# A change to a kernel

A Trainium2 kernel in raw Bass. Each change is traced through the code before it is run; then its result is given, and at the end why.

## The inputs

From the reference program:

~~~python
D_MODEL = 1024
BATCH = 1
SEQ = 256
DEPTH = 2
CHUNK = 64
N_META = 16
BLOCK = 128
N_MIXERS = 3
HEAD_DIM = 64
N_HEADS = D_MODEL // HEAD_DIM
N_KV_HEADS = 4
KV_GROUP = N_HEADS // N_KV_HEADS
KV_DIM = N_KV_HEADS * HEAD_DIM
WINDOW = 128
WINDOW_CHUNKS = WINDOW // CHUNK
ROPE_THETA = 10000.0
D_LRU = D_MODEL
LRU_BLOCK = 256
N_LRU_BLOCKS = D_LRU // LRU_BLOCK
CONV_WIDTH = 4
LRU_C = 8.0
D_FF = 2816
RMS_EPS = 1e-6
N_SB = len(range(0, DEPTH, N_MIXERS))
N_SWA = len(range(1, DEPTH, N_MIXERS))
N_LRU = len(range(2, DEPTH, N_MIXERS))
kernel_name = "hybrid_chunk_causal_sb_swa_rglru_macaron"
_drawn_inputs = setup_inputs
def setup_inputs(seed: int = 0) -> dict:
    key = jax.random.key(seed)
    ks = jax.random.split(key, 20)
    def nrm(k, shape, fan_in):
        return jax.random.normal(k, shape, jnp.float32) * fan_in ** -0.5
    u = jax.random.uniform(ks[18], (N_LRU, D_LRU), jnp.float32, minval=0.9, maxval=0.999)
    a_base = u ** (1.0 / LRU_C)
    lru_lambda = jnp.log(a_base) - jnp.log1p(-a_base)
    return {
        "x": jax.random.normal(ks[0], (BATCH, SEQ, D_MODEL), jnp.float32),
        "meta_tokens": jax.random.normal(ks[1], (N_META, D_MODEL), jnp.float32),
        "norm_g": 1.0 + 0.05 * jax.random.normal(ks[2], (DEPTH, 6, D_MODEL), jnp.float32),
        "ffn_w_gate": nrm(ks[3], (DEPTH, 2, D_MODEL, D_FF), D_MODEL),
        "ffn_w_up": nrm(ks[4], (DEPTH, 2, D_MODEL, D_FF), D_MODEL),
        "ffn_w_down": nrm(ks[5], (DEPTH, 2, D_FF, D_MODEL), D_FF),
        "sb_w_in": nrm(ks[6], (N_SB, D_MODEL, 3 * D_MODEL), D_MODEL),
        "sb_w_out": nrm(ks[7], (N_SB, D_MODEL, D_MODEL), D_MODEL),
        "swa_w_in": nrm(ks[8], (N_SWA, D_MODEL, D_MODEL + 2 * KV_DIM), D_MODEL),
        "swa_sinks": 0.5 * jax.random.normal(ks[9], (N_SWA, N_HEADS), jnp.float32),
        "swa_w_out": nrm(ks[10], (N_SWA, D_MODEL, D_MODEL), D_MODEL),
        "lru_w_in": nrm(ks[11], (N_LRU, D_MODEL, 2 * D_LRU), D_MODEL),
        "lru_conv_w": nrm(ks[12], (N_LRU, CONV_WIDTH, D_LRU), CONV_WIDTH),
        "lru_conv_b": 0.01 * jax.random.normal(ks[13], (N_LRU, D_LRU), jnp.float32),
        "lru_w_a": nrm(ks[14], (N_LRU, N_LRU_BLOCKS, LRU_BLOCK, LRU_BLOCK), LRU_BLOCK),
        "lru_b_a": 0.01 * jax.random.normal(ks[15], (N_LRU, D_LRU), jnp.float32),
        "lru_w_x": nrm(ks[16], (N_LRU, N_LRU_BLOCKS, LRU_BLOCK, LRU_BLOCK), LRU_BLOCK),
        "lru_b_x": 0.01 * jax.random.normal(ks[17], (N_LRU, D_LRU), jnp.float32),
        "lru_lambda": lru_lambda,
        "lru_w_out": nrm(ks[19], (N_LRU, D_LRU, D_MODEL), D_LRU),
    }
def setup_inputs(seed=0):
    import zlib
    import numpy as np
    out = dict(_drawn_inputs(seed))
    spreads = {}
    factors = {'swa_sinks': 8.0}
    for name, (base, spread) in spreads.items():
        noise = np.random.default_rng([zlib.crc32(name.encode()), seed]).standard_normal(out[name].shape)
        drawn = base * np.exp(spread * noise) if base else spread * noise
        out[name] = __import__('jax').numpy.asarray(drawn.astype(out[name].dtype))
    for name, factor in factors.items():
        out[name] = (out[name] * factor).astype(out[name].dtype)
    return out
~~~

## The kernel

This version passes the check below. Parts that the changes do not touch are left out, as marked.

~~~python
from contextlib import ExitStack
import numpy as np
import concourse.bass as bass
from concourse import mybir
P = 128
D = 1024
KT = D // P
SEQ = 256
META = 16
L = META + SEQ
DEPTH = 2
FF = 2816
HD = 64
NH = D // HD
# ... lines 15 to 27 left out
SB_COL = [16, 288, 0]
SB_W = 432
SB_PAD = P - 16
PAIRS = NH // 2
# ... lines 32 to 36 left out
Z_BANK, C_BANK, O_BANK = 2, 4, 6
# ... lines 38 to 61 left out
SW_OUT = [(6, 0), (6, 1), (7, 0), (7, 1), (5, 0), (5, 1), (0, 0), (1, 0)]
# ... lines 63 to 66 left out
for _n, _w in (("ident", P), ("ones", P), ("mask_sb", SB_W), ("tri", P), ("mask_sw", SW_W),
# ... lines 68 to 98 left out
def out_tile(ps, t, d):
    if t.kind == "swa":
        bank, half = SW_OUT[d]
        return ps[:, bank, 256 * half:256 * half + 256]
# ... lines 103 to 129 left out
def build(nc, first_in, x_in, gains_in, sinks_in, row_in, panels_in, const_in, out):
    ctx = ExitStack()
    with ctx:
# ... lines 133 to 136 left out
        ps = ctx.enter_context(nc.psum_tensor("ps", [P, 8, 512], F32))
# ... lines 138 to 145 left out
        with ExitStack() as under:
            sp_hi = under.enter_context(nc.sbuf_tensor("sp_hi", [P, 2, 2, SB_W], F32R))
# ... lines 148 to 175 left out
        with ExitStack() as over:
# ... lines 177 to 180 left out
            z = mix_sb("z", [P, 2, 2, SB_PAD + SB_W])
            with ExitStack() as under:
                sp_lo = under.enter_context(nc.sbuf_tensor("sp_lo", [P, 2, 2, SB_W], F32R))
            sp = mix_sb("sp", [P, 2, 2, SB_W])
# ... lines 185 to 210 left out
        e = sq[:].rearrange("p a b -> p (a b)")[:, 0:4 * SB_W].rearrange("p (r a n) -> p r a n", r=2, a=2)
# ... lines 212 to 245 left out
        panel_done = sem("panel_done")
# ... lines 247 to 279 left out
        tile_drained = sem("tile_drained")
        vb_turned = sem("vb_turned")
        vb_saved_a = sem("vb_saved_a")
        vb_saved_d = sem("vb_saved_d")
# ... lines 284 to 291 left out
        z_ready = sem("z_ready")
# ... lines 293 to 300 left out
        d_ready = sem("d_ready")
# ... lines 302 to 304 left out
        ol_ready = sem("ol_ready")
# ... lines 306 to 372 left out
        def _(pool):
            nc.gpsimd.memset(post_ln[:], 0.0).then_inc(warm_zero, 1)
            pool.wait_ge(tile_drained, 1)
            for r in range(2):
                nc.gpsimd.memset(w[:, r, :, 0:SB_PAD], 0.0).then_inc(pad_zero, 1)
# ... lines 378 to 412 left out
        def _(a):
# ... lines 414 to 463 left out
            for t in SUBS:
                def scale_x():
                    nc.scalar.activation(xg[:], xT[:, 0, :], ACT.Copy,
                                         scale=gains[:, SUBS[t.u + 1].pre:SUBS[t.u + 1].pre + 1]).then_inc(xg_ready, 1)
                if t.kind == "ffn":
                    base = pairs_before[t.u]
                    def in_step(i, it):
                        conv_hi(t.g0 + i + 4, it)
                        j = i // 2
                        if i % 2 == 0:
                            a.wait_ge(gate_ready, base + j + 1 + 2 * it)
                            nc.scalar.activation(act[:, j % 2, :, t.t_in:L], act[:, j % 2, :, t.t_in:L],
                                                 ACT.Silu).then_inc(silu_ready, 1)
                        else:
                            a.wait_ge(h_ready, base + j + 1 + 2 * it)
                            nc.scalar.copy(h_hi[:, bass.ds(2 * j + 4 * it, 2), t.t_in:L],
                                           hid[:, j % 2, :, t.t_in:L]).then_inc(hh_ready, 1)
                    steps(a, 22, in_step)
                elif t.kind == "sb":
                    def soft(p):
                        r = p % 2
                        a.wait_ge(z_ready, p + 1)
                        if p >= 2:
                            a.wait_ge(c_done, p - 1)
                        nc.scalar.activation(e[:, r], z[:, r, :, SB_PAD:], ACT.Abs).then_inc(e_abs, 1)
                        a.wait_ge(e_abs, p + 1)
                        nc.scalar.activation(e[:, r], e[:, r], ACT.Exp, scale=-1.0).then_inc(e_exp, 1)
                        a.wait_ge(e_exp, p + 1)
                        nc.scalar.activation(e[:, r], e[:, r], ACT.Ln, bias=1.0).then_inc(e_ln, 1)
                    def sp_high(p):
                        a.wait_ge(sp_ready, p + 1)
                        nc.scalar.copy(sp_hi[:, p % 2], sp[:, p % 2]).then_inc(sph_ready, 1)
                    def weights(p):
                        a.wait_ge(d_ready, p + 1)
                        nc.scalar.activation(w[:, p % 2, :, SB_PAD:], w[:, p % 2, :, SB_PAD:], ACT.Exp)\
                            .then_inc(w_ready, 1)
                    def o_high(p):
                        a.wait_ge(o_done, 2 * p + 2)
                        nc.scalar.copy(o_hi[:, p, :], ps[:, O_BANK + p % 2, 0:L]).then_inc(oh_ready, 1)
# ... lines 503 to 509 stand in the diff
                    hi_halves(0, 2)
                    for n, name in enumerate(("tri", "ones")):
                        nc.scalar.copy(sums_w[:, n, :], cst(name)).then_inc(sums_w_ready, 1)
                    a.wait_ge(pad_zero, 2)
                    for st in range(SB_TILES + SB_FILL):
                        at = {st - SB_AT[g]: g for g in range(GROUPS)}
                        n0 = 2 + sum(sum(row) for row in SB_HI[:st])
                        ahead, between, behind = SB_HI[st]
                        if 4 in at:
                            o_high(2 * at[4])
                            o_high(2 * at[4] + 1)
                        hi_halves(n0, ahead)
                        if 1 in at:
                            save_v(at[1])
                        for k in (1, 2):
                            if k in at:
                                sp_high(2 * at[k] + k - 1)
                        for k in (0, 1):
                            if k in at:
                                soft(2 * at[k] + k)
                        hi_halves(n0 + ahead, between)
                        for k in (2, 3):
                            if k in at:
                                weights(2 * at[k] + k - 2)
                        hi_halves(n0 + ahead + between, behind)
                else:
                    def hi_halves(n0, n):
                        for i in range(n0, n0 + n):
                            hi_half(t.g0 + 4 + i // 2, i % 2)
                    def save_p(p):
                        for half in range(2):
                            a.wait_ge(pt_done, 2 * p + half + 1)
                            if p >= 2:
                                a.wait_ge(sw_o, p - 1)
                            nc.scalar.copy(p_t[:, p % 2, half], ps[:, 2 + half, 0:SW_TILES_T * P]).then_inc(pt_saved, 1)
# ... lines 545 to 561 left out
                    for st in range(SW_SLOTS + 1):
                        if 0 <= st - 4 < PAIRS:
# ... lines 564 to 578 left out
                        if 1 <= st - 2 < PAIRS:
                            exps(st - 2)
                        if 0 <= st - 4 < PAIRS:
# ... lines 582 to 591 left out
                elif t.kind == "sb":
# ... lines 593 to 651 left out
        def _(v):
# ... lines 653 to 709 left out
            for t in SUBS:
# ... lines 711 to 714 left out
                        j = i // 2
                        b0 = BANK_IN[i % 4][0]
                        v.wait_ge(panel_done, t.g0 + i + 1 + 4 * it)
                        if i % 2 == 0:
                            nc.vector.tensor_tensor(act[:, j % 2, :, t0:L], ps[:, b0:b0 + 2, t0:L],
                                                    spread(rms_inv, 2, t0), ALU.mult).then_inc(gate_ready, 1)
                            conv_lo(t.g0 + i + 4, it)
                        else:
                            v.wait_ge(silu_ready, base + j + 1 + 2 * it)
                            nc.vector.tensor_tensor(hid[:, j % 2, :, t0:L], act[:, j % 2, :, t0:L],
                                                    ps[:, b0:b0 + 2, t0:L], ALU.mult).then_inc(h_ready, 1)
                            conv_lo(t.g0 + i + 4, it)
                            v.wait_ge(hh_ready, base + j + 1 + 2 * it)
                            nc.vector.tensor_tensor(h_lo[:, bass.ds(2 * j + 4 * it, 2), t0:L],
                                                    hid[:, j % 2, :, t0:L],
                                                    h_hi[:, bass.ds(2 * j + 4 * it, 2), t0:L].bitcast(F32),
                                                    ALU.subtract).then_inc(hl_ready, 1)
                            v.wait_ge(hl_ready, base + j + 1 + 2 * it)
                    steps(v, 22, in_step)
                if t.kind == "sb":
                    v.wait_ge(const_in_sem, 16)
                    def drain_head(i):
                        b0, r0 = BANK_IN[i][0], KT * i
                        v.wait_ge(panel_done, t.g0 + i + 1)
                        nc.vector.tensor_tensor(qkv[:, r0:r0 + 2, :], ps[:, b0:b0 + 2, 0:L],
                                                spread(rms_inv, 2, 0), ALU.mult).then_inc(tile_drained, 1)
                    def drain_tile(n):
                        i, c = 3 + n // 2, n % 2
                        if c == 0:
                            v.wait_ge(tile_done, n // 2 + 1)
                        else:
                            v.wait_ge(panel_done, t.g0 + i + 1)
                        nc.vector.tensor_tensor(qkv[:, KT * (i % 3) + 2 * (i // 3) + c, :], ps[:, c, 0:L],
                                                rms_inv[:], ALU.mult).then_inc(tile_drained, 1)
                    mask = cst("mask_sb").unsqueeze(1).broadcast_to([P, 2, SB_W])
                    def logits(p):
# ... lines 751 to 757 stand in the diff
                        v.wait_ge(e_ln, p + 1)
                        if p >= 2:
                            v.wait_ge(c_done, p - 1)
                        nc.vector.scalar_tensor_tensor(out=sp[:, p % 2], in0=z[:, p % 2, :, SB_PAD:], scalar=0.0,
                                                       in1=e[:, p % 2], op0=ALU.max,
                                                       op1=ALU.add).then_inc(sp_ready, 1)
                    def sp_low(p):
                        v.wait_ge(sph_ready, p + 1)
                        nc.vector.tensor_tensor(sp_lo[:, p % 2], sp[:, p % 2], sp_hi[:, p % 2].bitcast(F32),
                                                ALU.subtract).then_inc(spl_ready, 1)
                    def log_weights(p):
                        r = p % 2
                        v.wait_ge(c_done, p + 1)
                        if p >= 2:
                            v.wait_ge(o_done, 2 * p - 2)
                        nc.vector.tensor_tensor(main_cols(w[:, r]), main_cols(z[:, r]), sums_p, ALU.subtract)
                        c0, c1 = SB_PAD + 144, SB_PAD + 288
                        nc.vector.tensor_tensor(w[:, r, :, c0:c1], z[:, r, :, c0:c1], sums_q[:, :, 0:144], ALU.subtract)
                        nc.vector.tensor_tensor(end_cols(w[:, r]), end_cols(z[:, r]),
                                                sums_q[:, :, 144:176].rearrange("p a (s n) -> p a s n", s=2),
                                                ALU.subtract).then_inc(d_ready, 1)
                    def o_low(p):
                        v.wait_ge(oh_ready, p + 1)
                        nc.vector.tensor_tensor(o_lo[:, p, :], ps[:, O_BANK + p % 2, 0:L],
                                                o_hi[:, p, :].bitcast(F32), ALU.subtract).then_inc(ol_ready, 1)
# ... lines 783 to 789 stand in the diff
                    def lo_halves(n0, n):
                        for i in range(n0, n0 + n):
                            lo_half(t.g0 + 4 + i // 2, i % 2)
                    v.wait_ge(pad_zero, 2)
                    for st in range(SB_TILES + SB_FILL):
                        at = {st - SB_AT[g]: g for g in range(GROUPS)}
                        n0 = sum(sum(row) for row in SB_LO[:st])
                        ahead, between, behind = SB_LO[st]
                        if st < SB_TILES:
                            drain_tile(st)
                        for k in (1, 2):
                            if k in at:
                                softplus(2 * at[k] + k - 1)
                        lo_halves(n0, ahead)
                        if 4 in at:
                            o_low(2 * at[4])
                            o_low(2 * at[4] + 1)
                        for k in (0, 1):
                            if k in at:
                                logits(2 * at[k] + k)
                        if 1 in at:
                            save_v(at[1])
                        lo_halves(n0 + ahead, between)
                        for k in (2, 3):
                            if k in at:
                                log_weights(2 * at[k] + k - 2)
                        for k in (1, 2):
                            if k in at:
                                sp_low(2 * at[k] + k - 1)
                        lo_halves(n0 + ahead + between, behind)
                elif t.kind == "swa":
                    v.wait_ge(const_in_sem, 16)
                    def lo_halves(n0, n):
                        for i in range(n0, n0 + n):
                            lo_half(t.g0 + 4 + i // 2, i % 2)
                    def drain_head(i):
# ... lines 826 to 858 left out
                                k0, k1 = SW_COL[c], SW_COL[c] + SW_KEYS[c]
                                nc.vector.tensor_tensor_reduce(
                                    out=s[:, p % 3, half, k0:k1], in0=ps[:, half, k0:k1], in1=cst("mask_sw", P, k0, k1),
                                    scale=-SCALE, scalar=neg_sinks[:, h:h + 1], op0=ALU.add, op1=ALU.min,
                                    accum_out=neg[:, p % 3, half, c:c + 1]).then_inc(neg_ready, 1)
                    def normalise(p):
                        q = p % 3
                        v.wait_ge(snk_exp, 2 * p + 2)
                        v.wait_ge(p_exp, 4 * p + 4)
                        nc.vector.tensor_tensor(den[:, q], tot[:, q], snk[:, q], ALU.add).then_inc(den_ready, 1)
                        v.wait_ge(den_ready, p + 1)
                        nc.vector.reciprocal(inv[:, q], den[:, q]).then_inc(inv_ready, 1)
                        v.wait_ge(inv_ready, p + 1)
                        for half in range(2):
                            for c in range(2):
                                k0, k1 = SW_COL[c], SW_COL[c] + SW_KEYS[c]
                                nc.vector.tensor_scalar(s[:, q, half, k0:k1], s[:, q, half, k0:k1],
                                                        inv[:, q, half, c:c + 1], None, ALU.mult).then_inc(p_ready, 1)
                    def o_low(p):
                        v.wait_ge(oh_ready, 8 + p + 1)
                        nc.vector.tensor_tensor(sw_lo[:, p, :], ps[:, 4, 0:SEQ], sw_hi[:, p, :].bitcast(F32),
                                                ALU.subtract).then_inc(ol_ready, 1)
                    for i in range(3):
                        drain_head(i)
                    v.wait_ge(sinks_landed, 16)
                    nc.vector.tensor_scalar(neg_sinks[:], sinks[:], -1.0, None, ALU.mult).then_inc(sinks_ready, 1)
                    v.wait_ge(sinks_ready, 1)
                    for st in range(SW_SLOTS + 1):
                        n0 = sum(SW_LO[:st])
                        if 0 <= st - 3 < PAIRS:
                            normalise(st - 3)
                        lo_halves(n0, 1)
                        if st < SW_TILES:
                            drain_tile(st)
                        if st == 0:
                            rope(0)
# ... lines 895 to 904 stand in the diff
                elif t.kind == "sb":
                    conv_lo(t.end)
                    conv_lo(t.end + 1)
                    lo_half(t.end + 2, 0)
                if t.u == 5:
                    def weighted(n):
                        v.wait_ge(tok_sq, n + 1)
                        nc.vector.tensor_tensor(gf[:, n, :], ps[:, TOK_BANK + n, :],
                                                gain_row[:, 512 * (n % 2):512 * (n % 2) + 512],
                                                ALU.mult).then_inc(gf_ready, 1)
                    def bias(m):
                        v.wait_ge(tok_sq, 2 * m + 1)
                        nc.vector.scalar_tensor_tensor(out=f_bias[:, m:m + 1], in0=f_ms[:, m, 0:1],
                                                       scalar=t.factor ** -2 / D, in1=eps_tok[:, m:m + 1],
                                                       op0=ALU.mult, op1=ALU.add).then_inc(f_bias_ready, 1)
                    def result(n):
                        v.wait_ge(tok_post, n // 2 + 1)
                        v.wait_ge(gf_ready, n + 1)
                        nc.vector.scalar_tensor_tensor(out=gf[:, n, :], in0=gf[:, n, :],
                                                       scalar=post_tok[:, n // 2:n // 2 + 1], in1=x_tok[:, n, :],
                                                       op0=ALU.mult, op1=ALU.add).then_inc(res_ready, 1)
                    v.wait_ge(xt_sq, 4)
                    nc.vector.tensor_tensor(x_tot[:], x_ms[:, :, 0], x_ms[:, :, 1], ALU.add).then_inc(xt_sum, 1)
                    v.wait_ge(xt_sum, 1)
                    nc.vector.tensor_scalar(eps_tok[:], x_tot[:], t.factor ** -2 * EPS / D, t.factor ** -2 * EPS * EPS,
                                            ALU.mult, ALU.add).then_inc(eps_tok_ready, 1)
                    v.wait_ge(eps_tok_ready, 1)
                    v.wait_ge(row_landed, 16)
                    v.wait_ge(xt_saved, 4)
                    bias(0)
                    weighted(0)
                    weighted(1)
                    result(0)
                    bias(1)
                    weighted(2)
                    result(1)
# ... lines 941 to 1014 left out
        def _(pe):
# ... lines 1016 to 1020 left out
            for t in SUBS:
# ... lines 1022 to 1098 left out
                    for k in range(2, KT - 1):
                        head_high(k)
                        head_low(k)
                    head_end(KT - 1)
                def in_panel(i, it):
                    g = t.g0 + i
                    if i > 3:
                        done, n = (gate_ready, h_ready)[i % 2], pairs_before[t.u] + (i - 4) // 2 + 1
                        pe.wait_ge(done, n + 2 * it)
                    for c in range(2):
                        if i == 3 and c == 1:
                            pe.wait_ge(pre_var, t.u + 1)
                        for k in range(KT):
                            if c == 0 and k in (0, 4):
                                pe.wait_ge(lo_ready, 2 * g + 1 + k // 4 + 8 * it)
                            mm = three(ps[:, BANK_IN[i % 4][c], t0:L], g % SLOTS, 256 * k + P * c,
                                       y_hi[:, k, t0:L], y_lo[:, k, t0:L], k == 0, k == KT - 1)
                    mm.then_inc(panel_done, 1)
                for i in range(head, 3):
                    in_panel(i, 0)
                if t.u == 0:
                    pe.wait_ge(const_in_sem, 16)
                    pe.wait_ge(x_acc, 3)
                    nc.tensor.matmul(ps[:, BANK_PRE, t0:L], cst("ones"), fT[:, 0, t0:L],
                                     start=True, stop=True).then_inc(pre_sum, 1)
                if t.kind == "ffn":
                    in_panel(3, 0)
                    steps(pe, t.n_in - 4, lambda i, it: in_panel(i + 4, it))
                if t.kind == "sb":
                    def in_tile(n):
                        i, c = 3 + n // 2, n % 2
                        g = t.g0 + i
                        pe.wait_ge(lo_ready, 2 * g + 2)
                        pe.wait_ge(tile_drained, 1 if n < 2 else n + 2)
                        for k in range(KT):
                            mm = three(ps[:, c, 0:L], g % SLOTS, 256 * k + P * c, y_hi[:, k, :], y_lo[:, k, :],
# ... lines 1135 to 1158 stand in the diff
                        pe.wait_ge(spl_ready, p + 1)
# ... lines 1160 to 1167 stand in the diff
                            pe.wait_ge(sums_w_ready, 2)
                        n0b = sums_q[:, :, 0:144]
                        ends = sums_q[:, :, 144:176].rearrange("p a (s n) -> p a s n", s=2)
                        later = sums_q.rearrange("p a (s n) -> p a s n", n=16)[:, :, 8::2, :]
                        for i, part in enumerate((high, low)):
                            src = part.rearrange("p a (s n) -> p a s n", n=16)
                            nc.tensor.matmul(sums_p[:, :, 0, :], tri, part[:, :, 16:144], start=(i == 0), stop=(i == 1),
                                             skip_group_check=True)
                            nc.tensor.matmul(sums_p[:, :, 1, :], tri, part[:, :, 288:416], start=False, stop=(i == 1),
                                             skip_group_check=True)
                            nc.tensor.matmul(n0b, tri, part[:, :, 144:288], start=(i == 0), stop=False,
                                             skip_group_check=True)
                            nc.tensor.matmul(n0b, ones, part[:, :, 288:432], start=False, stop=False,
                                             skip_group_check=True)
                            nc.tensor.matmul(ends, tri, src[:, :, 0::26, :], start=False, stop=False,
                                             skip_group_check=True)
                            mm = nc.tensor.matmul(later, ones, part[:, :, 0:16].unsqueeze(2).broadcast_to([P, 2, 2, 16]),
                                                  start=False, stop=(i == 1), skip_group_check=True)
# ... lines 1186 to 1193 stand in the diff
                            for half in range(2):
                                r, h = slice(HD * half, HD * half + HD), 2 * p + half
                                mm = nc.tensor.matmul(ps[r, O_BANK + p % 2, SB_Q0[n] - back:L],
                                                      v_tok[:, n, HD * h:HD * h + HD],
                                                      w[:, p % 2, half, src - back:src + L - SB_Q0[n]],
                                                      start=(n == 0), stop=(n == 2), skip_group_check=True)
                                if n == 2:
                                    mm.then_inc(o_done, 1)
                    def out_column(d, js, first, last):
                        for j in js:
                            g = t.g_out + j
                            for c in range(2):
                                mm = three(ps[:, bank_out(t)[d], 0:L], g % SLOTS, D * c + P * d, o_hi[:, 2 * j + c, :],
                                           o_lo[:, 2 * j + c, :], first and j == 0 and c == 0, last and c == 1)
                        return mm
                    pe.wait_ge(const_in_sem, 16)
                    pe.wait_ge(pre_var, t.u + 1)
                    for st in range(SB_TILES + SB_FILL):
                        if st < SB_TILES:
                            in_tile(st)
                        else:
                            d = st - SB_TILES
                            pe.wait_ge(lo_ready, 2 * (t.g_out + 2) + 2)
                            pe.wait_ge(ol_ready, 6)
                            pe.wait_ge(tile_drained, SB_TILES + 3)
                            if d == 2:
                                pe.wait_ge(z_ready, PAIRS)
                            out_column(d, range(3), True, False)
                        for g in range(GROUPS):
# ... lines 1223 to 1230 stand in the diff
                            elif k == 3:
                                running_sums(2 * g + 1)
                            elif k == 4:
                                values(2 * g)
                                values(2 * g + 1)
                elif t.kind == "swa":
                    def in_tile(n):
                        g, c = t.g0 + 3 + n // 2, n % 2
                        pe.wait_ge(lo_ready, 2 * g + 2)
                        if n == 1:
                            pe.wait_ge(pre_var, t.u + 1)
                        if n >= 2:
                            pe.wait_ge(sw_drained, n + 2)
                        for k in range(KT):
                            mm = three(ps[:, 6 + c, META:L], g % SLOTS, 256 * k + P * c, y_hi[:, k, META:L],
                                       y_lo[:, k, META:L], k == 0, k == KT - 1)
                        mm.then_inc(panel_done if c else sw_tile, 1)
                    def rotate(b):
                        pe.wait_ge(sw_drained, 2 * b + 1)
                        if b >= 2:
                            pe.wait_ge(rs_ready, b)
                        for c in range(2):
                            if b == 0:
                                mm = nc.tensor.matmul(ps[:, c, 0:L], cst("rot"), qkv[:, SW_K + c, :],
                                                      start=True, stop=True)
                            else:
                                mm = nc.tensor.matmul(ps[:, 5, SEQ * c:SEQ * c + SEQ], cst("rot"),
                                                      qkv[:, SW_Q + 2 * b - 2 + c, META:L], start=True, stop=True,
                                                      skip_group_check=True)
                        mm.then_inc(rot_done, 1)
                    def scores(p):
                        kv = p // 2
                        pe.wait_ge(roped, 2 + p // 2)
                        if p == 0:
                            pe.wait_ge(kx_ready, 2)
                        if p >= 1:
                            pe.wait_ge(neg_ready, 4 * p)
                        joined = p >= SW_JOINED
                        if p == SW_JOINED:
                            pe.wait_ge(far_ready, 4)
                        for at, tok, n in [SW_RUNS[0], (SW_COL[1], 0, SW_KEYS[1])] if joined else SW_RUNS:
                            q0 = META if at == 0 else META + P
                            for half in range(2):
                                r = slice(HD * half, HD * half + HD)
                                if joined and at > 0:
                                    keys = (k_far if half == kv % 2 else kx_far)[r, kv // 2]
                                else:
                                    keys = qkv[r, SW_K + kv // 2] if half == kv % 2 else kx[r, kv // 2]
                                mm = nc.tensor.matmul(ps[:, half, at:at + n], qkv[r, SW_Q + p, q0:q0 + P],
                                                      keys[:, tok:tok + n], start=True, stop=True,
                                                      skip_group_check=True)
                        mm.then_inc(s_done, 1)
# ... lines 1283 to 1296 left out
                    def values(p):
                        vc = slice(HD * (p // 2), HD * (p // 2) + HD)
                        pe.wait_ge(pt_saved, 2 * p + 2)
                        if p >= 1:
                            pe.wait_ge(ol_ready, 8 + p)
                        for n, (c, tile) in enumerate(SW_WIN):
                            for half in range(2):
                                r = slice(HD * half, HD * half + HD)
                                mm = nc.tensor.matmul(ps[r, 4, P * c:P * c + P], vt[:, n, vc],
                                                      p_t[:, p % 2, half, P * tile:P * tile + P],
                                                      start=(n % 2 == 0), stop=(n % 2 == 1), skip_group_check=True)
                        mm.then_inc(sw_o, 1)
                    def turn_v():
                        pe.wait_ge(win_ready, 8)
                        for n in range(4):
                            for c in range(2):
                                at = 256 * (n % 2) + P * c
                                mm = nc.tensor.transpose(ps[:, 2 + n // 2, at:at + P], v_win[:, c, n, :], cst("ident"))
                            if n % 2:
                                mm.then_inc(v_turned, 1)
                    def out_unit(j, n):
                        g = t.g_out + j
                        pe.wait_ge(lo_ready, 2 * g + 2)
                        pe.wait_ge(ol_ready, 8 + 2 * j + 2)
                        if j == 0 and n < 2:
                            pe.wait_ge(sw_drained, 8 + n)
                        elif j == 0 and n == 2:
                            pe.wait_ge(rs_ready, 5)
                        elif j == 0:
                            pe.wait_ge(neg_ready, 4 * PAIRS)
                        for d in (2 * n, 2 * n + 1):
                            for c in range(2):
                                opens = j == c == 0 and (d % 2 == 0 or n == 3)
                                mm = three(out_tile(ps, t, d), g % SLOTS, D * c + P * d, sw_hi[:, 2 * j + c, :],
                                           sw_lo[:, 2 * j + c, :], opens, j == 3 and c == 1, shared=n < 3)
                            if j == 3:
                                mm.then_inc(f_done, 1)
                        if j < 3 and n == 3:
                            mm.then_inc(panel_done, 1)
                    pe.wait_ge(const_in_sem, 16)
                    for st in range(SW_SLOTS):
                        if st < SW_TILES:
                            in_tile(st)
                        for unit in SW_FILL.get(st, []):
                            out_unit(*unit)
                        if st == 0:
                            rotate(0)
# ... lines 1344 to 1355 stand in the diff
                        out_unit(*unit)
                    for n in range(4):
                        out_unit(3, n)
                if t.u == 5:
                    def token_three(n, slot, c, hh, hl, first, last):
                        at = D * c + 512 * (n % 2)
                        dst, cols = ps[:, TOK_BANK + n, :], slice(META + P * (n // 2), META + P * (n // 2) + P)
                        nc.tensor.matmul(dst, hh[:, cols], w_lo[:, slot, at:at + 512], start=first, stop=False)
                        nc.tensor.matmul(dst, hh[:, cols], w_hi[:, slot, at:at + 512], start=False, stop=False)
                        return nc.tensor.matmul(dst, hl[:, cols], w_hi[:, slot, at:at + 512], start=False, stop=last)
                    def token_panel(i, first=False):
                        g = t.g_out + i
                        pe.wait_ge(lo_ready, 2 * g + 2)
                        pe.wait_ge(hl_ready, pairs_before[5] + i + 1)
                        for c in range(2):
                            for n in range(4):
                                if first and c == 0 and n % 2 == 0:
                                    pe.wait_ge((gate_ready, h_ready)[n // 2], pairs_before[5] + 10)
                                mm = token_three(n, g % SLOTS, c, h_hi[:, 2 * i + c, :],
                                                 h_lo[:, 2 * i + c, :], first and c == 0, False)
                        mm.then_inc(panel_done, 1)
                    token_panel(0, first=True)
                    pe.wait_ge(gate_ready, pairs_before[5] + 11)
                    pe.wait_ge(h_ready, pairs_before[5] + 11)
                    for n in range(4):
                        for j in range(4):
                            mm = nc.tensor.transpose(ps[:, X_BANK + n, P * j:P * j + P],
                                                     xT[:, 4 * (n % 2) + j, META + P * (n // 2):META + P * (n // 2) + P],
                                                     cst("ident"))
                        mm.then_inc(x_turned, 1)
                    for i in range(1, t.n_out - 1):
                        token_panel(i)
                    i = t.n_out - 1
                    g = t.g_out + i
                    pe.wait_ge(lo_ready, 2 * g + 2)
                    pe.wait_ge(hl_ready, pairs_before[5] + i + 1)
# ... lines 1392 to 1414 left out
                def post_sums():
                    if not stays(t, 0):
                        pe.wait_ge(f_saved, 3 * t.u + 2)
                    for i, (c0, c1) in enumerate(token_halves(t)):
                        bank = bank_half(t)[i]
                        pe.wait_ge(f_sq, 7 * t.u + 5)
                        mm = nc.tensor.matmul(ps[:, bank, c0:c1], cst("ones"), sq[:, 6, c0:c1], start=True, stop=False)
# ... lines 1422 to 1424 left out
                        nc.tensor.matmul(ps[:, bank, c0:c1], cst("ones"), sq[:, 0, c0:c1], start=False, stop=False)
                        pe.wait_ge(f_sq, 7 * t.u + 6 + i)
                        nc.tensor.matmul(ps[:, bank, c0:c1], cst("ones"), sq[:, 7, c0:c1],
# ... lines 1428 to 1431 left out
                if t.kind == "sb":
                    pe.wait_ge(d_ready, PAIRS)
                    for j in range(t.n_out - 1):
                        for d in range(SB_FILL, KT):
                            if j == 0 and d >= KT - 2:
                                pe.wait_ge(ol_ready, d + 1)
# ... lines 1438 to 1443 left out
                elif t.kind == "swa":
# ... lines 1445 to 1449 left out
def constants():
# ... lines 1451 to 1455 left out
    for n in range(3):
# ... lines 1457 to 1459 left out
        part("mask_sb")[:, SB_COL[n]:SB_COL[n] + len(q)] = np.where(seen, 0, HIDDEN)
# ... lines 1461 to 1482 left out
def panels(inputs):
    parts = []
    for t in SUBS:
# ... lines 1486 to 1490 left out
        elif t.kind == "sb":
# ... lines 1492 to 1527 left out
~~~

## The check

Each version is built for the chip and then run in the instruction-level simulator with its race detector on. The run must end, and the outputs must be finite and agree with the reference within bounds. A version can fail by a data race, a semaphore race, a deadlock, NaN or inf, wrong values, a read of memory that it has not written, or a refusal by the build. The simulator fills memory that was never written with NaN and refuses most reads of bytes that still belong to an earlier tile.

## Change 1, to the kernel above

~~~diff
--- before.py
+++ after.py
@@ -503,7 +503,7 @@
                     def save_v(g):
                         a.wait_ge(vb_turned, 2 * g + 1)
                         nc.scalar.copy(v_tok[:, :, 256 * g:256 * g + P],
-                                       ps[:, C_BANK, 0:3 * P].rearrange("p (n f) -> p n f", n=3)).then_inc(vb_saved_a, 1)
+                                       ps[:, O_BANK, 0:3 * P].rearrange("p (n f) -> p n f", n=3)).then_inc(vb_saved_a, 1)
                     def hi_halves(n0, n):
                         for i in range(n0, n0 + n):
                             hi_half(t.g0 + 4 + i // 2, i % 2)
@@ -751,7 +751,8 @@
                         v.wait_ge(z_done, p + 1)
                         if p >= 2:
                             v.wait_ge(d_ready, p - 1)
-                        nc.vector.scalar_tensor_tensor(out=z[:, p % 2, :, SB_PAD:], in0=ps[:, Z_BANK:Z_BANK + 2, 0:SB_W],
+                        bank = Z_BANK if p % 2 == 0 else C_BANK
+                        nc.vector.scalar_tensor_tensor(out=z[:, p % 2, :, SB_PAD:], in0=ps[:, bank:bank + 2, 0:SB_W],
                                                        scalar=SCALE, in1=mask, op0=ALU.mult,
                                                        op1=ALU.add).then_inc(z_ready, 1)
                     def softplus(p):
@@ -783,7 +784,7 @@
                     def save_v(g):
                         v.wait_ge(vb_turned, 2 * g + 2)
                         nc.vector.tensor_copy(v_tok[:, :, 256 * g + P:256 * g + 2 * P],
-                                              ps[:, C_BANK + 1, 0:3 * P].rearrange("p (n f) -> p n f", n=3))\
+                                              ps[:, O_BANK + 1, 0:3 * P].rearrange("p (n f) -> p n f", n=3))\
                             .then_inc(vb_saved_d, 1)
                     for i in range(3):
                         drain_head(i)
@@ -895,10 +896,10 @@
                             rope(1)
                         elif st in (2, 4, 6):
                             rope(st // 2 + 1)
+                        if 0 <= st - 4 < PAIRS:
+                            o_low(st - 4)
                         if 0 <= st - 1 < PAIRS:
                             logits(st - 1)
-                        if 0 <= st - 4 < PAIRS:
-                            o_low(st - 4)
                         lo_halves(n0 + 1, SW_LO[st] - 1)
                 if t.kind == "ffn":
                     steps(v, n_split(t), lambda i, it: conv_lo(t.g_out + i + 4, it))
@@ -1135,24 +1136,27 @@
                                        k == 0, k == KT - 1)
                         mm.then_inc(panel_done if c else tile_done, 1)
                     def scores(p):
+                        bank = Z_BANK if p % 2 == 0 else C_BANK
                         pe.wait_ge(tile_drained, 2 if p < 2 else 6 * (p // 2) + 1)
-                        if p >= 1:
-                            pe.wait_ge(z_ready, p)
+                        if p >= 2 and p % 2 == 0:
+                            pe.wait_ge(z_ready, p - 1)
+                        elif p >= 2:
+                            pe.wait_ge(d_ready, p - 1)
                         for n in (2, 0, 1):
                             k0, width = SB_KEY[n], L - SB_Q0[n]
                             for half in range(2):
                                 r = slice(HD * half, HD * half + HD)
-                                mm = nc.tensor.matmul(ps[:, Z_BANK + half, SB_COL[n]:SB_COL[n] + width],
+                                mm = nc.tensor.matmul(ps[:, bank + half, SB_COL[n]:SB_COL[n] + width],
                                                       qkv[r, KT + p, k0:k0 + P],
                                                       qkv[r, p, SB_Q0[n]:L], start=True, stop=True)
                         mm.then_inc(z_done, 1)
                     def turn_v(g):
                         pe.wait_ge(tile_drained, 3 if g == 0 else 6 * g + 3)
                         if g > 0:
-                            pe.wait_ge(d_ready, 2 * g)
+                            pe.wait_ge(ol_ready, 2 * g)
                         for c in range(2):
                             for n in range(3):
-                                mm = nc.tensor.transpose(ps[:, C_BANK + c, P * n:P * n + P],
+                                mm = nc.tensor.transpose(ps[:, O_BANK + c, P * n:P * n + P],
                                                          qkv[:, 2 * KT + 2 * g + c, SB_KEY[n]:SB_KEY[n] + P], cst("ident"))
                             mm.then_inc(vb_turned, 1)
                     def running_sums(p):
@@ -1160,8 +1164,7 @@
                         if p % 2:
                             pe.wait_ge(d_ready, p)
                         else:
-                            pe.wait_ge(vb_saved_a, p // 2 + 1)
-                            pe.wait_ge(vb_saved_d, p // 2 + 1)
+                            pe.wait_ge(z_ready, p + 2)
                         tri, ones = sums_w[:, 0, :], sums_w[:, 1, :]
                         high, low = sp_hi[:, p % 2], sp_lo[:, p % 2]
                         if p == 0:
@@ -1186,8 +1189,9 @@
                         mm.then_inc(c_done, 1)
                     def values(p):
                         pe.wait_ge(w_ready, p + 1)
-                        if p >= 2:
-                            pe.wait_ge(ol_ready, p - 1)
+                        if p % 2 == 0:
+                            pe.wait_ge(vb_saved_a, p // 2 + 1)
+                            pe.wait_ge(vb_saved_d, p // 2 + 1)
                         for n in range(3):
                             back = SB_PAD if n == 2 else 0
                             src = SB_PAD + SB_COL[n]
@@ -1223,8 +1227,8 @@
                             k = st - SB_AT[g]
                             if k == 0:
                                 scores(2 * g)
+                                scores(2 * g + 1)
                             elif k == 1:
-                                scores(2 * g + 1)
                                 turn_v(g)
                             elif k == 2:
                                 running_sums(2 * g)
@@ -1344,12 +1348,12 @@
                             rotate(1)
                         elif st in (2, 4, 6):
                             rotate(st // 2 + 1)
+                        if 0 <= st - 4 < PAIRS:
+                            values(st - 4)
                         if 0 <= st - 1 < PAIRS:
                             scores(st - 1)
                         if st == 1:
                             turn_v()
-                        if 0 <= st - 4 < PAIRS:
-                            values(st - 4)
                         if 0 <= st - 3 < PAIRS:
                             turn(st - 3)
                     for unit in SW_LAST:
~~~

### Trace

**Step 1. Hunks in order.**
- ACT `save_v`: source moves from `C_BANK` (4) to `O_BANK` (6).
- DVE sb `logits`: source is banks 2,3 for even p and 4,5 for odd p.
- DVE `save_v`: source moves from bank 5 to bank 7.
- DVE swa: `o_low(st - 4)` now precedes `logits(st - 1)`.
- PE sb `scores`: bank by parity. `z_ready >= p` for p >= 1 becomes `z_ready >= p - 1` (even p >= 2) or `d_ready >= p - 1` (odd p >= 3).
- PE `turn_v`: destination banks 6,7; `d_ready 2g` becomes `ol_ready 2g`.
- PE `running_sums`, even p: the two `vb_saved` waits become `z_ready >= p + 2`.
- PE `values`: `ol_ready p - 1` goes; even p waits on `vb_saved_a/d`.
- PE loop: `scores(2g+1)` moves from k = 1 to k = 0.
- PE swa: `values(st - 4)` precedes `scores(st - 1)`.

**Step 2. `save_v` and `turn_v` in banks 6,7.** Transposes write columns 0:384 of banks 6 and 7, each followed by `vb_turned`. ACT reads bank 6 after 2g+1, DVE reads bank 7 after 2g+2. Both are 4-byte PSUM reads by engines that have PSUM access. What was in 6,7 before? For g = 1, `values(0)` and `values(1)` left outputs there, read by `o_high` and then by `o_low`, which waits on `oh_ready`. `ol_ready >= 2` means `o_low(0)` and `o_low(1)` are complete, so both readers are done. For g = 3, `ol_ready >= 6` covers pairs 4 and 5. For g = 0, the earlier user of bank 7 is the pre-norm sum, and `pe.wait_ge(pre_var, t.u + 1)` stands before the loop. That likely hands the banks over cleanly.

**Step 3. `values`.** For p = 2, bank 6 holds turned V of group 1. `vb_saved_a >= 2` and `vb_saved_d >= 2` cover both readers before PE writes. For p = 3, bank 7 was covered by the same waits, because PE issues in program order. The removed `ol_ready >= p - 1` protected `o_low(p - 2)`; `turn_v(1)` already waited for `ol_ready >= 2`. Data order also holds, since `v_tok` of the group is saved by those same increments.

**Step 4. Sums in banks 4,5.** `running_sums(0)` must follow the read of `scores(1)` by `logits(1)`: `z_ready >= 2` says so. `running_sums(1)` waits `d_ready >= 1`, so `log_weights(0)` has read. For p = 2, `scores(3)` earlier on PE waited `d_ready >= 2`, and `z_ready >= 4` covers `logits(3)`. For p = 6 the numbers are `d_ready >= 6` and `z_ready >= 8`. The views `sums_p` and `sums_q` are declared in left-out lines; their use together with `C_BANK` is consistent with banks 4,5. Later groups close.

**Step 5. Even `scores`.** `scores(2)` reuses banks 2,3 after `z_ready >= 1`, which is `logits(0)`. `scores(6)` waits for 5, which is `logits(4)`. The out columns that reuse Z banks wait `z_ready >= PAIRS`. Nothing is left open there.

**Step 6. Odd `scores`, first trip.** For p = 1 neither new branch applies, since both demand p >= 2. The only wait inside the function is `pe.wait_ge(tile_drained, 2 if p < 2 else ...)`, that is `tile_drained >= 2`. The old `z_ready >= 1` is gone for p = 1. The destination is now banks 4,5 rather than 2,3. Who used banks 4,5 last?

The head panels 0, 1, 2 go to `BANK_IN[i]`, read by `drain_head(i)` as `ps[:, b0:b0 + 2, 0:L]`, one increment of `tile_drained` each. The map is left out but can be recovered.
- sb `in_tile(0)` and `in_tile(1)` write banks 0 and 1 after `tile_drained >= 1`, which points to `BANK_IN[0]` = 0,1.
- `scores(0)` writes 2,3 after `tile_drained >= 2`, which points to `BANK_IN[1]` = 2,3.
- `in_panel` waits `pre_var` only for i = 3, c = 1; swa `in_tile(1)` waits `pre_var` before writing bank 7, so `BANK_IN[3]` = 6,7.
- Panel 2 therefore has 4,5.

Its drain is the third increment. `tile_drained >= 2` leaves `drain_head(2)` free to be still reading banks 4,5, or not yet started, while `scores(1)` writes there.

**Step 7. Does another wait order it?** On PE, everything before `scores(1)` counts. `in_tile(n)` waits `1 if n < 2 else n + 2`: `in_tile(0)` and `in_tile(1)` wait for 1, `in_tile(2)` for 4. So the gap is closed only if group 0 starts at st >= 2. `lo_ready >= 2g + 2` with g = g0 + 3 concerns a weight panel before those converted in this DVE loop, whose first `lo_half` is g0 + 4, so it gives no visible order after `drain_head(2)`. `pre_var` precedes the norm factor that the drains use. `const_in_sem` is unrelated.

`SB_AT` is left out. The passing `turn_v(0)`, at `SB_AT[0] + 1`, carries its own `tile_drained >= 3`, and `scores(0)` its own `>= 2`. Both waits would be redundant after `in_tile(2)`. Both earn their place with `SB_AT[0] = 0`, the natural start of a pipeline whose group 0 needs only head panels.

With start 0, PE runs `in_tile(0)`, `scores(0)`, `scores(1)` with nothing above `tile_drained >= 2`. DVE reads 4,5 in `drain_head(2)`. The old form was safe twice over: other banks, and `z_ready >= 1`, whose producer follows `drain_head(2)` on DVE. The Trainium skill's PSUM page says a TensorE write and a VectorE read of one bank and quadrant at once collide, unarbitrated.

**Step 8. Deadlock question.** `scores(2g+1)` now waits `d_ready >= 2g` at k = 0. `log_weights(2g-1)` is at k = 3 of the previous group and needs `running_sums(2g-1)`, issued earlier if groups start at least three slots apart. K tiles of group g come six tiles apart after group 1, so that is plausible. `turn_v(g)` needs `values(2g-1)`, four slots into group g-1, and the loop over g issues the older group first. No cycle is visible.

**Step 9. swa.** PE `values(st - 4)` needs `pt_saved >= 2p + 2`, fed by `turn(p)`, issued at st - 1. `ol_ready >= 8 + p` needs `o_low(p - 1)`, one slot back. DVE `o_low` before `logits` needs `values(st - 4)`, now ahead of `scores(st - 1)` on PE. ACT's save and output-copy order is partly left out; its printed `exps(st - 2)` depends on earlier logits. No circular wait shows.

**Step 10. Forecast.** The steady state is well guarded. The first odd pair is not: `scores(1)` inherits a threshold of 2 while its new banks need the third drain. An unordered PE write against a DVE read of banks 4,5 is the likely first failure, with the unseen `SB_AT[0]` as the remaining doubt, since a start of 2 or later would hide it.

Verdict before the run: it fails with a data race (chance of passing: 25 in 100).

### Result

The version failed with a data race.

~~~text
PsumBankConflict: PSUM bank conflict (core 0): PE WRITE(ps) and the earlier DVE READ(ps) both use PSUM bank 4, partitions 0-31, and nothing orders them: the earlier instruction is DVE instruction #165 and engine PE is only synchronized with DVE instructions through #164.
Prior Instruction I-1601 : DVE TensorTensor wait:S[panel_done]>=36 out=[dt.float32@qkv_set+4352:[[6528, 128], [1, 544]]] in=[dt.float32@ps_set+2048:[[4096, 128], [512, 2], [1, 272]], dt.float32@rms_inv_set:[[272, 128], [0, 2], [1, 272]]] op=AluOpType.mult  update:S[tile_drained]++1
Current Instruction I-4144 :  PE Matmult wait:S[tile_drained]>=2 out=[dt.float32@ps_set+2048:[[4096, 128], [1, 16]]] in=[dt.float32@qkv_set+528:[[6528, 64], [1, 16]], dt.float32@qkv_set+2592:[[6528, 64], [1, 128]]] start_tensor_calc=True stop_tensor_calc=True tile_size=(64, 128) tile_position=(0, 0) 
~~~

## Trying a fix

Step 6 already found this fault. The DVE read waits panel_done>=36 and fills qkv from +4352 (16*272), so it is `drain_head(2)`; the PE write at ps+2048 (bank 4), waiting tile_drained>=2, reads qkv+528, so it is `scores(1)`. Its threshold must be 3.

~~~diff
--- before.py
+++ after.py
@@ -1138,5 +1138,5 @@
                     def scores(p):
                         bank = Z_BANK if p % 2 == 0 else C_BANK
-                        pe.wait_ge(tile_drained, 2 if p < 2 else 6 * (p // 2) + 1)
+                        pe.wait_ge(tile_drained, p + 2 if p < 2 else 6 * (p // 2) + 1)
                         if p >= 2 and p % 2 == 0:
                             pe.wait_ge(z_ready, p - 1)
~~~

`scores(0)` still waits for 2 and `scores(1)` now for 3, the count that `drain_head(2)` gives. That drain needs only panel 2, issued on PE before the loop, so no cycle arises. Later pairs keep their thresholds, and their bank handovers count out. What could remain hidden is the earlier use of banks 6 and 7 before `turn_v(0)`, or the left-out ACT order in the swa part; both look sound, so a pass is likely. Chance of passing: 87 in 100.

The patched version passed the check.

The pass confirms that waiting for the third drain before `scores(1)` closes the race in the simulator; the patched version was not run on a chip. The patch cures the fault and gives up no legal overlap. A restored `z_ready >= 1` for p = 1 would order more than needed. The forecast's "needs only panel 2" is false: `drain_head` also reads `rms_inv`, though that closes no cycle. No run tested the other hunks alone.

## Why change 1 failed

The rule that decides is the check's: two engines may use one PSUM bank in the same quadrant of 32 partitions only where a wait or a draining barrier orders them, whichever bytes they touch. Before the change, `scores(1)` wrote banks 2 and 3 behind a wait on `logits(0)`, which follows all three head drains on DVE.

A chip could be harmed too: the Trainium skill's PSUM page says a TensorE write against a VectorE read of one bank and quadrant raises an error and corrupts the read, and an early write destroys undrained values (not run).

The trace in hindsight. Step 6 decided the case, and its bank map was inferred because `BANK_IN` is left out; the message confirms bank 4 for the third drain. Step 7's `SB_AT[0] = 0` was a guess: `in_tile(2)` waits for 4, so synchronisation through #164 shows only that the group starts before slot 2. Steps 2 and 4 rested on the unseen bank of the pre-norm sum and on the `sums_p` and `sums_q` views. The patched version, with all other hunks in place, passes, so the doubts of steps 8 and 9 about a deadlock close in the simulator.

To carry over. When a matmul output moves to other PSUM banks, find the last use of the new banks by another engine and recount the inherited wait for the first trip, where the reuse branches guarded by an index do not apply.
